# A change to a kernel

A Trainium2 kernel in raw Bass. Each change is traced through the code before it is run; then its result is given, and at the end why.

## The inputs

From the reference program:

~~~python
D_MODEL = 1024
BATCH = 1
SEQ = 2048
DEPTH = 1
EPS = 1e-6
NEG_INF = -1e30
ATTN_HEADS = 8
ATTN_KV_HEADS = 2
ATTN_HEAD_DIM = 64
ATTN_WIDTH = ATTN_HEADS * ATTN_HEAD_DIM
ATTN_KV_WIDTH = ATTN_KV_HEADS * ATTN_HEAD_DIM
WINDOW = 128
BLOCK = 128
NUM_BUCKETS = 32
MAX_DISTANCE = 128
GLA_HEADS = 4
GLA_KEY_DIM = 64
GLA_VALUE_DIM = 128
GLA_KEY_WIDTH = GLA_HEADS * GLA_KEY_DIM
GLA_WIDTH = GLA_HEADS * GLA_VALUE_DIM
GLA_GATE_RANK = 16
GLA_GATE_NORMALIZER = 16.0
GLA_CHUNK = 64
MIX_WIDTH = ATTN_WIDTH + GLA_WIDTH
SPLIT_SIZES = (ATTN_WIDTH, ATTN_KV_WIDTH, ATTN_KV_WIDTH, ATTN_WIDTH,
               GLA_KEY_WIDTH, GLA_KEY_WIDTH, GLA_WIDTH, GLA_WIDTH, GLA_GATE_RANK)
N_IN = sum(SPLIT_SIZES)
kernel_name = "hybrid_swa_sink_gla_parallel_heads"
_drawn_inputs = setup_inputs
def setup_inputs(seed: int = 0) -> dict:
    key = jax.random.key(seed)
    ks = jax.random.split(key, 11)
    nrm = jax.random.normal
    return {
        "x": nrm(ks[0], (BATCH, SEQ, D_MODEL), jnp.float32),
        "norm_gain": 1.0 + 0.01 * nrm(ks[1], (DEPTH, D_MODEL), jnp.float32),
        "w_in": nrm(ks[2], (DEPTH, D_MODEL, N_IN), jnp.float32) * D_MODEL ** -0.5,
        "w_gate_up": nrm(ks[3], (DEPTH, GLA_GATE_RANK, GLA_KEY_WIDTH), jnp.float32) * GLA_GATE_RANK ** -0.5,
        "b_gate": 0.1 * nrm(ks[4], (DEPTH, GLA_KEY_WIDTH), jnp.float32),
        "rel_bias": 0.1 * nrm(ks[5], (NUM_BUCKETS, ATTN_HEADS), jnp.float32),
        "sinks": 0.5 * nrm(ks[6], (DEPTH, ATTN_HEADS), jnp.float32),
        "gla_norm_gain": 1.0 + 0.01 * nrm(ks[7], (DEPTH, GLA_VALUE_DIM), jnp.float32),
        "w_out": nrm(ks[8], (DEPTH, MIX_WIDTH, D_MODEL), jnp.float32) * MIX_WIDTH ** -0.5,
        "final_norm_gain": 1.0 + 0.01 * nrm(ks[9], (D_MODEL,), jnp.float32),
    }
def setup_inputs(seed=0):
    import zlib
    import numpy as np
    out = dict(_drawn_inputs(seed))
    spreads = {}
    factors = {'norm_gain': 6.528,
     'b_gate': 3.321,
     'rel_bias': 8.0,
     'sinks': 8.0,
     'gla_norm_gain': 8.0,
     'final_norm_gain': 5.703}
    for name, (base, spread) in spreads.items():
        noise = np.random.default_rng([zlib.crc32(name.encode()), seed]).standard_normal(out[name].shape)
        drawn = base * np.exp(spread * noise) if base else spread * noise
        out[name] = __import__('jax').numpy.asarray(drawn.astype(out[name].dtype))
    for name, factor in factors.items():
        out[name] = (out[name] * factor).astype(out[name].dtype)
    return out
~~~

## The kernel

This version passes the check below. Parts that the changes do not touch are left out, as marked.

~~~python
from contextlib import ExitStack
import numpy as np
import concourse.bass as bass
from concourse import mybir
F32 = mybir.dt.float32
F32R = mybir.dt.float32r
BF16 = mybir.dt.bfloat16
ALU = mybir.AluOpType
ACT = mybir.ActivationFunctionType
P = 128
D = 1024
S = 2048
T = S // P
KT = D // P
# ... lines 15 to 20 left out
GH, GK, GV, GR, GC = 4, 64, 128, 16, 64
# ... lines 22 to 29 left out
N_IN = C_R + GR
HALF = KT // 2
NW = 512
G_ZA, G_ZG, G_KV, G_Q, G_QK, G_V, G_OUT0, G_OUT1 = range(8)
# ... lines 34 to 51 left out
def a_filled(t, k):
    return 9 * t + (k - 3)
def a_bank(k):
# ... lines 55 to 66 stand in the diff
    if isinstance(t, int) and t == T:
        return 4 * t - 4 + g
    return 4 * t + (g - 2)
def acc_prior(t, g):
    if isinstance(t, int) and t == 0:
        return 0
    if isinstance(t, int) and t == T:
        return 2 * t + (g - 4) // 2
    return 2 * t + (g // 2 - 1)
def is_t(t, n):
    return isinstance(t, int) and t == n
def steps(eng, body):
    body(0, 0)
    body(1, 1)
    with eng.Fori(2, T - 2, 2) as t:
# ... lines 82 to 85 left out
def hybrid_block(nc, x, norm_gain, w_in, w_gate_up, b_gate, rel_bias, sinks, gla_norm_gain, w_out,
                 final_norm_gain, out):
    x_t = x.rearrange("o (t p) d -> (o t) p d", p=P)
    out_t = out.rearrange("o (t p) d -> (o t) p d", p=P)
# ... lines 90 to 95 stand in the diff
            return ctx.enter_context(nc.sbuf_tensor(name, shape, dt))
        def bank(name):
            return ctx.enter_context(nc.psum_tensor(name, [P, 512], F32))
        def sem(name):
            return ctx.enter_context(nc.semaphore(name))
        w_block = [sb(f"w_block{i}", [P, 2, KT, NW], F32R) for i in range(3)]
        xb = sb("xb", [P, 2, D])
        ht = sb("ht", [P, 2, 2, KT, P], F32R)
# ... lines 104 to 106 left out
        stage_r = sb("stage_r", [P, KT, GR])
        ident = sb("ident", [P, P])
# ... lines 109 to 115 left out
        w_r = sb("w_r", [P, KT, 2 * GR], F32R)
        r_t = sb("r_t", [2 * GR + 1, P])
        w_up = sb("w_up", [2 * GR + 1, GKW])
# ... lines 119 to 128 left out
        x_loaded = [sem(f"x_loaded{i}") for i in range(2)]
# ... lines 130 to 145 left out
        ss_ready = sem("ss_ready")
        ms_ready = sem("ms_ready")
# ... lines 148 to 153 stand in the diff
            eng.sem_inc(held, 1)
        def square_x(act, n, slot, loads):
            act.wait_ge(x_loaded[slot], loads)
            nc.scalar.activation(junk[:], xb[:, slot, :], ACT.Square,
                                 accum_out=ss[:, slot:slot + 1]).then_inc(ss_ready, 1)
        def rstd_x(pool, n, slot):
            pool.wait_ge(ss_ready, n + 1)
            hold(pool)
            nc.gpsimd.tensor_scalar(ms[:, slot:slot + 1], ss[:, slot:slot + 1], 1.0 / D, EPS,
                                    ALU.mult, ALU.add).then_inc(ms_ready, 1)
            pool.wait_ge(ms_ready, n + 1)
            nc.gpsimd.tensor_tensor(rstd[:, slot:slot + 1], ms[:, slot:slot + 1], half[:, 0:1],
                                    ALU.pow).then_inc(rstd_ready, 1)
        def scale_x(dve, n, slot):
            dve.wait_ge(rstd_ready, n + 1)
            nc.vector.tensor_scalar(xb[:, slot, :], xb[:, slot, :], rstd[:, slot:slot + 1], None,
                                    ALU.mult).then_inc(h_ready, 1)
        def raw_pair(g, i):
            if g == G_OUT1:
                return raw_out[:, i % 2]
            return raw_w[:, i]
        def load_raw(sp, g, i):
            c0, n = G_COLS[g]
            if g == G_OUT1:
# ... lines 178 to 201 left out
        def split_hi(act, g, kts):
            for kt in kts:
                raw, dst, gain = split_views(g, kt)
                if g >= G_QK and kt == 0:
                    act.wait_ge(acc_filled, 4 * T - (3, 2, 0, 0)[g - G_QK])
                if g == G_OUT1 and kt == 0:
                    act.wait_ge(w_lo, split_count(G_OUT0, KT - 1))
                if g == G_OUT1:
                    act.wait_ge(raw_out_loaded[(kt // 2) % 2], 32 * (kt // 4 + 1))
                else:
                    act.wait_ge(raw_loaded[kt // 2], 32 * (g + 1))
                nc.scalar.activation(dst[:, 0], raw, ACT.Copy, scale=gain).then_inc(w_hi, 1)
        def split_lo(dve, g, kts):
            for kt in kts:
                raw, dst, gain = split_views(g, kt)
                dve.wait_ge(w_hi, split_count(g, kt))
                nc.vector.scalar_tensor_tensor(out=dst[:, 1], in0=raw, scalar=gain, in1=dst[:, 0].bitcast(F32),
                                               op0=ALU.mult, op1=ALU.subtract).then_inc(w_lo, 1)
        def split_r_hi():
            nc.scalar.wait_ge(raw_r_loaded, 16)
            for kt in range(KT):
                nc.scalar.activation(w_r[:, kt, 0:GR], stage_r[:, kt, :], ACT.Copy,
                                     scale=gain_col[:, kt:kt + 1]).then_inc(w_r_hi, 1)
        def split_r_lo():
            for kt in range(KT):
                nc.vector.wait_ge(w_r_hi, kt + 1)
# ... lines 228 to 233 stand in the diff
        oa = bank("oa")
        with ExitStack() as pa:
# ... lines 236 to 252 left out
            acc_filled = sem("acc_filled")
            acc_drained = [sem(f"acc_drained{i}") for i in range(2)]
            tp_filled = sem("tp_filled")
# ... lines 256 to 276 left out
            def a_data(eng, t, k):
                eng.wait_ge(tp_drained[a_bank(k)], a_prior(t, k) + 1)
        with ExitStack() as pb:
# ... lines 280 to 284 left out
            mix_t = sbb("mix_t", [P, 2, KT, P], F32R)
# ... lines 286 to 310 left out
            rb = tp[2]
# ... lines 312 to 317 left out
            b_acc_filled = sem("b_acc_filled")
            b_acc_drained = [sem(f"b_acc_drained{i}") for i in range(2)]
            b_tp_filled = sem("b_tp_filled")
            b_tp_drained = [sem(f"b_tp_drained{i}") for i in range(2)]
            r_filled = sem("r_filled")
            rt_copied = sem("rt_copied")
# ... lines 324 to 344 left out
            mix_hi = sem("mix_hi")
# ... lines 346 to 356 left out
            def b_data(eng, t, k):
                eng.wait_ge(b_tp_drained[k % 2], b_prior(t, k) + 1)
# ... lines 359 to 361 left out
        with nc.Block() as block:
            @block.sync
            def _(sp):
                sp.dma_start(xb[:, 0, :], x_t[0]).then_inc(x_loaded[0], 16)
# ... lines 366 to 369 left out
                sp.dma_start(xb[:, 1, :], x_t[1]).then_inc(x_loaded[1], 16)
# ... lines 371 to 375 left out
                sp.dma_start(w_up[0:GR, :], w_gate_up[0]).then_inc(const_loaded, 16)
                sp.dma_start(w_up[GR:2 * GR, :], w_gate_up[0]).then_inc(const_loaded, 16)
                sp.dma_start(w_up[2 * GR:, :], b_gate).then_inc(const_loaded, 16)
                for g in (G_ZG, G_KV, G_Q):
# ... lines 380 to 388 left out
                sp.wait_ge(tp_filled, 2)
                sp.dma_start(xb[:, 0, :], x_t[2]).then_inc(x_loaded[0], 16)
                sp.dma_start(stage_r[:], w_in_k[:, :, C_R:N_IN]).then_inc(raw_r_loaded, 16)
# ... lines 392 to 397 stand in the diff
                    if not (isinstance(t, int) and t == 0):
# ... lines 399 to 407 stand in the diff
                    step(t, 0, t + 3)
# ... lines 409 to 416 left out
                for i in range(2):
                    load_raw(sp, G_OUT1, i)
# ... lines 419 to 421 left out
                sp.dma_start(yb[:, 0, :], x_t[0]).then_inc(y_loaded[0], 16)
                sp.dma_start(gain_row[:], final_norm_gain.partition_broadcast(P))\
                  .then_inc(gain_loaded_b, 16)
                sp.wait_ge(mixa_stored, 16 * T)
# ... lines 426 to 431 stand in the diff
                        sp.dma_start(out_t[t - 2], yb[:, p, :]).then_inc(out_stored[p], 16)
                    if is_t(t, T):
                        return
                    if not is_t(t, 0):
                        settle(sp)
                        sp.wait_ge(b_tp_filled, b_filled(t, 1))
                        sp.dma_start(mix[:], mix_dram[t]).then_inc(mix_loaded, 16)
                        if not is_t(t, 1):
# ... lines 440 to 457 stand in the diff
                sp.dma_start(out_t[T - 1], yb[:, (T - 1) % 2, :]).then_inc(out_stored[(T - 1) % 2], 16)
# ... lines 459 to 461 left out
            def _(pool):
                nc.gpsimd.memset(half[:], -0.5).then_inc(const_set, 1)
                nc.gpsimd.memset(ident[:], 0.0).then_inc(ident_set, 1)
                pool.wait_ge(ident_set, 1)
                nc.gpsimd.affine_select(out=ident[:], in_=ident[:], compare_op=ALU.not_equal,
                                        fill=1.0, base=0, pattern=[[-1, P]],
                                        channel_multiplier=1).then_inc(ident_set, 1)
                nc.gpsimd.memset(r_t[:], 1.0).then_inc(const_set, 1)
# ... lines 470 to 473 left out
                rstd_x(pool, 0, 0)
# ... lines 475 to 484 left out
                def step(t, p):
                    first = isinstance(t, int) and t == 0
                    tail = isinstance(t, int) and t == T
                    if not tail:
                        rstd_x(pool, t + 1, 1 - p)
# ... lines 490 to 492 left out
                        if not (isinstance(t, int) and t < 2):
# ... lines 494 to 504 left out
                    if not tail:
                        pool.wait_ge(rec_ready, 4 * t + 4)
                        pool.wait_ge(acc_drained[1], 2 * t + 1)
                        if not (isinstance(t, int) and t < 2):
# ... lines 509 to 519 left out
                def step(t, p):
                    if not is_t(t, 0):
                        pool.wait_ge(at_copied, t)
                        hold(pool)
                        nc.gpsimd.affine_select(
                            out=a_t[:], in_=a_t[:], compare_op=ALU.is_ge, fill=0.0, base=0,
# ... lines 526 to 533 stand in the diff
                        nc.gpsimd.tensor_scalar(ms4[:], ss4[:], 1.0 / GV, EPS, ALU.mult, ALU.add)\
                            .then_inc(ms4_ready, 1)
# ... lines 536 to 554 left out
            def _(act):
                nc.scalar.preload_act_table_set("natural_log_exp_and_others")
# ... lines 557 to 562 stand in the diff
                                         ACT.Copy).then_inc(h_hi, 1)
                split_hi(act, G_ZA, range(2))
                for j in range(2):
                    act.wait_ge(tp_filled, j + 1)
                    nc.scalar.activation(ht[:, 0, 0, HALF * j:HALF * j + HALF, :],
                                         tp[j][:, :].rearrange("p (k c) -> p k c", c=P),
                                         ACT.Copy).then_inc(h_hi, 1)
                split_hi(act, G_ZA, range(2, KT))
                split_hi(act, G_ZG, range(KT))
                def step(t, p):
                    first = isinstance(t, int) and t == 0
                    second = isinstance(t, int) and t == 1
                    tail = isinstance(t, int) and t == T
                    cols = P if second else 2 * P
                    if not tail:
                        square_x(act, t + 1, 1 - p, 8 * t + (16 if p == 0 else 24))
                    if not first:
                        act.wait_ge(tp_filled, a_filled(t, 0))
                        nc.scalar.activation(q2t[:, 0:4, :], tp[a_bank(0)][:, :].rearrange(
                            "p (h c) -> p h c", c=P), ACT.Copy).then_inc(tp_drained[a_bank(0)], 1)
                    def exp_z(j):
                        act.wait_ge(acc_filled, 4 * t + (j + 1))
# ... lines 585 to 588 left out
                        nc.scalar.activation(ez[:, 2 + j, :], acc[j][:, :], ACT.Copy)\
# ... lines 590 to 596 left out
                    def probs_t_out(j):
                        act.wait_ge(tp_filled, a_filled(t, 2 + j))
                        b = a_bank(2 + j)
                        src = tp[b][:, :].rearrange("p (h s c) -> p h s c", h=2, s=2)
                        nc.scalar.activation(probs_t[:, 2 * j:2 * j + 2, 0:cols // P, :], src[:, :, 0:cols // P, :],
                                             ACT.Copy).then_inc(tp_drained[b], 1)
                    last = isinstance(t, int) and t == T - 1
                    if not tail:
                        exp_z(0)
                    if first:
                        split_hi(act, G_KV, range(KT))
                    if last:
                        split_hi(act, G_QK, range(2))
                    if tail:
                        split_hi(act, G_V, range(4, 8))
                    if not first:
                        exps(0)
                    if last:
                        split_hi(act, G_QK, range(2, 4))
# ... lines 616 to 622 left out
                    if first:
                        split_hi(act, G_Q, range(KT))
                    if not first:
                        probs_t_out(2)
                    if last:
                        split_hi(act, G_QK, range(4, 8))
                    if not tail:
                        h_part_hi(t, 0, 1 - p)
                        h_part_hi(t, 1, 1 - p)
                        act.wait_ge(tp_filled, a_filled(t, 8))
                        nc.scalar.activation(k2t[:, :, p, :, :], tp[a_bank(8)][:, :].rearrange(
                            "p (s h c) -> p s h c", s=2, h=AKV), ACT.Copy)\
                            .then_inc(tp_drained[a_bank(8)], 1)
                        act.wait_ge(acc_filled, 4 * t + 4)
                        if not first:
                            act.wait_ge(tp_filled, a_filled(t, 1))
                        nc.scalar.activation(q2[:, :, 0:AD], acc[1][:, :].rearrange(
                            "p (h d) -> p h d", d=AD), ACT.Copy, scale=AD ** -0.5).then_inc(q_hi, 1)
                    if is_t(t, T - 2):
                        split_r_hi()
                    if last:
                        split_hi(act, G_V, range(4))
                steps(act, step)
                pass_a_done(act)
                def hi_part(t, k, dst, counter):
                    act.wait_ge(b_tp_filled, b_filled(t, k))
                    nc.scalar.activation(dst, tp[k % 2][:, :].rearrange("p (k c) -> p k c", c=P),
                                         ACT.Copy).then_inc(counter, 1)
                def square_y(t, p):
# ... lines 652 to 671 stand in the diff
                            "p (j c) -> p j c", c=P), ACT.Copy)
# ... lines 673 to 679 stand in the diff
                                             scale=GK ** -0.5)
                        nc.scalar.activation(qk[:, GKW:], acc[0][:, GKW:], ACT.Copy)\
                            .then_inc(b_acc_drained[0], 1)
                        act.wait_ge(r_filled, 2 * t + 2)
                        if not first:
                            act.wait_ge(ls_ready, t)
                        y = rb[:, 256:512]
                        nc.scalar.activation(l_b[:], y, ACT.Abs).then_inc(l_ready, 1)
                        act.wait_ge(l_ready, 3 * t + 1)
# ... lines 689 to 695 stand in the diff
                        nc.scalar.activation(fexp[:], fsum[:], ACT.Exp, scale=1.0 / GATE_NORM)\
                            .then_inc(fexp_ready, 1)
                    if not first:
                        act.wait_ge(o_filled, t)
                        if not is_t(t, 1):
# ... lines 701 to 704 left out
                    if not tail:
# ... lines 706 to 708 left out
                        nc.scalar.activation(e_dn[:], bb, ACT.Exp, scale=-1.0 / GATE_NORM)\
# ... lines 710 to 724 stand in the diff
                square_y(T + 1, 1)
            @block.vector
            def _(dve):
                nc.vector.memset(line, NEG).then_inc(line_set, 1)
                nc.vector.memset(zline, 0.0).then_inc(line_set, 1)
                scale_x(dve, 0, 0)
                dve.wait_ge(ident_set, 2)
                nc.vector.tensor_copy(ident_r[:], ident[:]).then_inc(ident_set, 1)
                split_lo(dve, G_ZA, range(2))
                for j in range(2):
                    dve.wait_ge(h_hi, j + 1)
                    nc.vector.tensor_tensor(ht[:, 0, 1, HALF * j:HALF * j + HALF, :],
                                            tp[j][:, :].rearrange("p (k c) -> p k c", c=P),
                                            ht[:, 0, 0, HALF * j:HALF * j + HALF, :].bitcast(F32),
                                            ALU.subtract).then_inc(tp_drained[j], 1)
                split_lo(dve, G_ZA, range(2, KT))
                split_lo(dve, G_ZG, range(KT))
                def step(t, p):
                    first = isinstance(t, int) and t == 0
                    second = isinstance(t, int) and t == 1
                    tail = isinstance(t, int) and t == T
# ... lines 746 to 761 left out
                    def recip(j, c):
                        dve.wait_ge(e1_ready, 2 * t + (j + 1))
                        nc.vector.reciprocal(ez[:, j, 256 * c:256 * c + 256],
                                             ez[:, j, 256 * c:256 * c + 256]).then_inc(rec_ready, 1)
                    def probs_t_out(j):
                        dve.wait_ge(tp_filled, a_filled(t, 2 + j))
                        b = a_bank(2 + j)
                        src = tp[b][:, :].rearrange("p (h s c) -> p h s c", h=2, s=2)
                        nc.vector.tensor_copy(probs_t[:, 2 * j:2 * j + 2, 0:cols // P, :],
                                              src[:, :, 0:cols // P, :]).then_inc(tp_drained[b], 1)
                    if not tail:
                        scale_x(dve, t + 1, 1 - p)
                    last_tile = isinstance(t, int) and t == T - 1
                    if first:
                        split_lo(dve, G_KV, range(KT))
                        split_lo(dve, G_Q, range(KT))
                    if not first:
                        dve.wait_ge(tp_filled, a_filled(t, 1))
                        nc.vector.tensor_copy(q2t[:, 4:8, :], tp[a_bank(1)][:, :].rearrange(
                            "p (h c) -> p h c", c=P)).then_inc(tp_drained[a_bank(1)], 1)
                        if tail:
                            split_lo(dve, G_V, range(4, 6))
# ... lines 784 to 786 left out
                    if last_tile:
                        split_lo(dve, G_QK, range(2))
                    if tail:
                        split_lo(dve, G_V, range(6, 8))
                    if not (first or tail):
                        recip(0, 0)
# ... lines 793 to 796 left out
                    if last_tile:
                        split_lo(dve, G_QK, range(2, 4))
                    if not (first or tail):
                        recip(0, 1)
# ... lines 801 to 808 left out
                    if last_tile:
                        split_lo(dve, G_QK, range(4, 8))
                    if not tail:
                        if not first:
                            recip(1, 0)
                        dve.wait_ge(acc_filled, 4 * t + 3)
                        if not first:
                            dve.wait_ge(tp_filled, a_filled(t, 0))
# ... lines 817 to 835 left out
                    if not tail:
                        for k in range(2):
                            dve.wait_ge(h_hi, 2 * t + (3 + k))
                            nc.vector.tensor_tensor(
                                ht[:, 1 - p, 1, HALF * k:HALF * k + HALF, :],
                                tp[a_bank(6 + k)][:, :].rearrange("p (k c) -> p k c", c=P),
                                ht[:, 1 - p, 0, HALF * k:HALF * k + HALF, :].bitcast(F32),
                                ALU.subtract).then_inc(tp_drained[a_bank(6 + k)], 1)
# ... lines 844 to 857 stand in the diff
                        split_lo(dve, G_V, range(4))
# ... lines 859 to 861 left out
                def lo_part(t, k, dst, hi, counter, count):
                    dve.wait_ge(counter, count)
                    nc.vector.tensor_tensor(dst, tp[k % 2][:, :].rearrange("p (k c) -> p k c", c=P),
                                            hi.bitcast(F32), ALU.subtract).then_inc(b_tp_drained[k % 2], 1)
                def finish(t, p):
                    if is_t(t, 2):
                        dve.wait_ge(gain_loaded_b, 16)
                    dve.wait_ge(rsy_ready, t - 1)
                    nc.vector.scalar_tensor_tensor(out=yb[:, p, :], in0=yb[:, p, :], scalar=rsy[:, p:p + 1],
                                                   in1=gain_row[:], op0=ALU.mult, op1=ALU.mult)\
# ... lines 872 to 879 stand in the diff
                        dve.wait_ge(u_filled, t)
                        dve.wait_ge(state_ready, 2 * t)
# ... lines 882 to 889 stand in the diff
                                                       in1=l_b[:], op0=ALU.min, op1=ALU.subtract)\
# ... lines 891 to 901 left out
                            .then_inc(fsum_ready, 1)
# ... lines 903 to 910 stand in the diff
                        if not first:
                            dve.wait_ge(x_state, t)
# ... lines 913 to 918 stand in the diff
                            last = nc.vector.tensor_tensor(mix_g[:, o], o_b[o], mix_g[:, o], ALU.mult)
                        last.then_inc(mix_ready, 1)
                        lo_part(t, 1, mix_t[:, 1, HALF:KT, :], mix_t[:, 0, HALF:KT, :], mix_hi, 2 * t)
                    if not tail:
                        dve.wait_ge(decay_ready, t + 1)
                        dve.wait_ge(b_tp_filled, b_filled(t, 2))
                        nc.vector.tensor_tensor(q_dec[:], tp[0][:, 0:2 * P].rearrange(
# ... lines 926 to 936 stand in the diff
                        for g in range(2):
                            dve.wait_ge(b_acc_filled, acc_use(t, 2 + g) + 1)
# ... lines 939 to 946 left out
            def _(pe):
                def h_transposes(t, k, slot, xslot):
                    b = a_bank(6 + k)
                    for c in range(4):
                        kt = HALF * k + c
                        last = nc.tensor.transpose(tp[b][:, c * P:(c + 1) * P],
                                                   xb[:, xslot, kt * P:(kt + 1) * P], ident[:])
                    last.then_inc(tp_filled, 1)
                def project_b(b, g, p, kts, unsplit):
                    for kt in kts:
                        if unsplit:
                            pe.wait_ge(w_lo, split_count(g, kt))
                        for i, (a, w) in enumerate(((0, 0), (0, 1), (1, 0))):
                            last = nc.tensor.matmul(acc[b][:, :], ht[:, p, a, kt, :],
                                                    w_home[g][:, w, kt, :],
                                                    start=(kt == 0 and i == 0), stop=(kt == KT - 1 and i == 2))
                    if KT - 1 in kts:
                        last.then_inc(b_acc_filled, 1)
                def project_r(p):
                    for kt in range(KT):
                        for s in range(2):
                            last = nc.tensor.matmul(rb[0:2 * GR, 0:P], w_r[:, kt, :], ht[:, p, s, kt, :],
                                                    start=(kt == 0 and s == 0), stop=(kt == KT - 1 and s == 1))
                    last.then_inc(r_filled, 1)
                pe.wait_ge(ident_set, 2)
                pe.wait_ge(h_ready, 1)
                for j in range(2):
                    for c in range(4):
                        kt = HALF * j + c
                        last = nc.tensor.transpose(tp[j][:, c * P:(c + 1) * P],
                                                   xb[:, 0, kt * P:(kt + 1) * P], ident[:])
                    last.then_inc(tp_filled, 1)
                def step(t, p):
                    first = isinstance(t, int) and t == 0
                    second = isinstance(t, int) and t == 1
                    tail = isinstance(t, int) and t == T
                    def project(g, halves):
                        b, n = g % 2, G_COLS[g][1]
                        if 0 in halves and not (first and g < 2):
                            pe.wait_ge(acc_drained[b], 2 * t + g // 2)
                        for half_ in halves:
                            for kt in range(HALF * half_, HALF * half_ + HALF):
                                if first:
                                    pe.wait_ge(w_lo, split_count(g, kt))
                                hi, lo = ht[:, p, 0, kt, :], ht[:, p, 1, kt, :]
                                for i, (a, w) in enumerate(((hi, 0), (hi, 1), (lo, 0))):
                                    last = nc.tensor.matmul(acc[b][:, 0:n], a, w_home[g][:, w, kt, :],
                                                            start=(kt == 0 and i == 0),
                                                            stop=(kt == KT - 1 and i == 2))
                        if 1 in halves:
                            last.then_inc(acc_filled, 1)
                    def q_transposes(k):
# ... lines 999 to 1004 left out
                        last.then_inc(tp_filled, 1)
# ... lines 1006 to 1021 left out
                    def probs_transposes(j):
# ... lines 1023 to 1029 left out
                        last.then_inc(tp_filled, 1)
                    def attend(h0):
# ... lines 1032 to 1035 left out
                        for h in range(h0, h0 + 4):
                            if h % 2 == 0:
                                a_data(pe, t, 2 + h // 2)
# ... lines 1039 to 1045 left out
                    if tail:
                        for k in range(2):
                            a_data(pe, t - 1, 6 + k)
# ... lines 1049 to 1071 left out
                    else:
                        for k in range(2):
                            a_data(pe, t - 1, 6 + k)
                    project(G_ZA, (0,))
# ... lines 1076 to 1078 left out
                    project(G_ZA, (1,))
                    if not first:
                        scores(0)
                    project(G_ZG, (0,))
                    if not first:
                        scores(4)
                    project(G_ZG, (1,))
# ... lines 1086 to 1088 left out
                    project(G_KV, (0,))
# ... lines 1090 to 1093 left out
                    project(G_KV, (1,))
                    if not first:
                        attend(4)
                    pe.wait_ge(h_ready, t + 2)
# ... lines 1098 to 1104 stand in the diff
                        for h in range(AKV):
                            last = nc.tensor.matmul(
                                tp[a_bank(8)][:, (2 * s + h) * P:(2 * s + h + 1) * P],
# ... lines 1108 to 1118 stand in the diff
                    def output(g, kts):
                        if 0 in kts:
                            acc_free(2 + g)
                        for kt in kts:
                            if second:
                                pe.wait_ge(w_lo, split_count(G_OUT0 + g, kt))
                            for i, (a, w) in enumerate(((0, 0), (0, 1), (1, 0))):
                                last = nc.tensor.matmul(acc[g][:, :], mix_t[:, a, kt, :],
# ... lines 1127 to 1129 left out
                        if KT - 1 in kts:
                            last.then_inc(b_acc_filled, 1)
                    def mix_transposes():
                        tp_free(0)
                        pe.wait_ge(mix_loaded, 16 * t)
                        for c in range(HALF):
                            last = nc.tensor.transpose(tp[0][:, c * P:(c + 1) * P],
# ... lines 1137 to 1143 stand in the diff
                        for b in range(3):
# ... lines 1145 to 1155 stand in the diff
                            pe.wait_ge(x_state, t - 1)
                            pe.wait_ge(at_copied, t - 1)
# ... lines 1158 to 1164 left out
                    if not (first or tail):
# ... lines 1166 to 1172 stand in the diff
                            rows = slice(GK * (h % 2), GK * (h % 2) + GK)
# ... lines 1174 to 1180 left out
                    if not tail:
                        pe.wait_ge(rt_copied, t + 1)
                        for j in range(2):
                            last = nc.tensor.matmul(rb[:, 256 + j * P:256 + (j + 1) * P],
                                                    w_up[:, j * P:(j + 1) * P], r_t[:],
# ... lines 1186 to 1193 stand in the diff
                        pe.wait_ge(state_ready, 2 * t)
# ... lines 1195 to 1204 left out
                        else:
                            mix_transposes()
# ... lines 1207 to 1209 left out
                    if not first:
                        tp_free(1)
                        pe.wait_ge(mix_ready, t)
                        for c in range(HALF):
                            last = nc.tensor.transpose(tp[1][:, c * P:(c + 1) * P],
                                                       mix[:, AW + c * P:AW + (c + 1) * P], ident[:])
                        last.then_inc(b_tp_filled, 1)
                    if not tail:
                        tp_free(2)
                        acc_data(pe, t, 0)
                        for c in range(4):
                            last = nc.tensor.transpose(tp[0][:, c * P:(c + 1) * P],
                                                       qk[:, c * P:(c + 1) * P], ident[:])
                        last.then_inc(b_tp_filled, 1)
# ... lines 1224 to 1246 stand in the diff
                        last.then_inc(b_tp_filled, 1)
# ... lines 1248 to 1252 left out
def kernel(**inputs):
# ... lines 1254 to 1259 left out
    for name in _INS:
        a = _np.ascontiguousarray(inputs[name])
        arrays[f"in_{name}_dram"] = a
        args.append(nc.dram_tensor(f"in_{name}_dram", a.shape, _mybir.dt.from_np(a.dtype),
                                   kind="ExternalInput").ap())
    args.append(nc.dram_tensor("out_0_dram", (1, S, D), F32, kind="ExternalOutput").ap())
# ... lines 1266 to 1268 left out
~~~

## The check

Each version is built for the chip and then run in the instruction-level simulator with its race detector on. The run must end, and the outputs must be finite and agree with the reference within bounds. A version can fail by a data race, a semaphore race, a deadlock, NaN or inf, wrong values, a read of memory that it has not written, or a refusal by the build. The simulator fills memory that was never written with NaN and refuses most reads of bytes that still belong to an earlier tile. The race detector takes semaphore waits and drains, with what follows from them, as order. Queue order serves between TensorE's matmuls and transposes, except in the row-tile case below; on another engine it does not order a compute instruction's write after an earlier compute instruction's read, whatever the distance. It also counts as data races, when nothing orders them, two engines on one PSUM bank and 32-partition quadrant, reads included; two matmuls from different row tiles of one tiling mode into one bank and quadrant; and two Pool instructions in which different Q7 cores both read or both write the same 16 partitions, the cores being counted from each operand's start partition. A wait on an engine's compute instruction covers its earlier compute instructions. Most reads of SBUF or PSUM bytes last written under another tensor's name are refused, padding included.

## Change 1, to the kernel above

~~~diff
--- before.py
+++ after.py
@@ -55,12 +55,10 @@
     return (k + 2) % 3
 def a_prior(t, k):
     return 3 * t + (k - 4) // 3
-def b_short(t, k):
-    return isinstance(t, int) and (t == T or (t == T - 1 and k == 5))
 def b_filled(t, k):
-    return 6 * t + (k - (3 if b_short(t, k) else 1))
+    return 4 * t + (k - 1)
 def b_prior(t, k):
-    return 3 * t + (k // 2 - (2 if b_short(t, k) else 1))
+    return 2 * t + (k // 2 - 1)
 def acc_use(t, g):
     if isinstance(t, int) and t == 0:
         return g
@@ -90,6 +88,7 @@
     w_in_k = w_in.rearrange("l (k p) n -> (l p) k n", p=P)
     w_out_k = w_out.rearrange("l (k p) n -> (l p) k n", p=P)
     mix_dram = nc.dram_tensor("mix_scratch", (T, P, D), F32).ap()
+    ht_dram = nc.dram_tensor("ht_scratch", (T, P, 2 * KT * P), F32).ap()
     line_dram = nc.dram_tensor("bias_lines", (AH, P, 3 * P), F32)
     with ExitStack() as ctx:
         def sb(name, shape, dt=F32):
@@ -148,6 +147,8 @@
         rstd_ready = sem("rstd_ready")
         h_ready = sem("h_ready")
         h_hi = sem("h_hi")
+        ht_stored = sem("ht_stored")
+        ht_loaded = [sem(f"ht_loaded{i}") for i in range(2)]
         def settle(eng):
             eng.wait_ge(ident_set, 2)
         def hold(eng):
@@ -228,6 +229,8 @@
                 nc.vector.scalar_tensor_tensor(
                     out=w_r[:, kt, GR:], in0=stage_r[:, kt, :], scalar=gain_col[:, kt:kt + 1],
                     in1=w_r[:, kt, 0:GR].bitcast(F32), op0=ALU.mult, op1=ALU.subtract).then_inc(w_r_lo, 1)
+        def ht_bytes(slot):
+            return ht[:, slot].rearrange("p s k c -> p (s k c)").bitcast(F32)
         acc = [bank(f"acc{i}") for i in range(2)]
         tp = [bank(f"tp{i}") for i in range(3)]
         sc = [bank(f"sc{i}") for i in range(2)]
@@ -392,6 +395,10 @@
                 for i in range(HALF):
                     load_raw(sp, G_QK, i)
                 def step(t, p, index):
+                    if not is_t(t, 0):
+                        settle(sp)
+                        a_data(sp, t - 1, 7)
+                        sp.dma_start(ht_dram[t], ht_bytes(p)).then_inc(ht_stored, 16)
                     settle(sp)
                     sp.wait_ge(gate_ready, 2 * t + 2)
                     sp.dma_start(mix_dram[t, :, AW:D], gate_g[:, p, :]).then_inc(gate_stored, 16)
@@ -399,9 +406,10 @@
                         settle(sp)
                         sp.wait_ge(mixa_ready, t)
                         sp.dma_start(mix_dram[t - 1, :, 0:AW], mixa[:, 1 - p, :]).then_inc(mixa_stored, 16)
-                    settle(sp)
-                    sp.wait_ge(tp_filled, a_filled(t, 7))
-                    sp.dma_start(xb[:, 1 - p, :], x_t[index]).then_inc(x_loaded[1 - p], 16)
+                    if not (isinstance(t, int) and t > T - 3):
+                        settle(sp)
+                        sp.wait_ge(tp_filled, a_filled(t, 7))
+                        sp.dma_start(xb[:, 1 - p, :], x_t[index]).then_inc(x_loaded[1 - p], 16)
                 step(0, 0, 3)
                 step(1, 1, 4)
                 with sp.Fori(2, T - 4, 2) as t:
@@ -426,6 +434,14 @@
                 sp.wait_ge(gate_stored, 16 * T)
                 sp.dma_start(mix[:], mix_dram[0]).then_inc(mix_loaded, 16)
                 def step(t, p):
+                    if not (isinstance(t, int) and t >= T - 1):
+                        if is_t(t, 0):
+                            sp.wait_ge(ht_stored, 16 * (T - 1))
+                            sp.wait_ge(acc_filled, 4 * T)
+                        else:
+                            settle(sp)
+                            sp.wait_ge(b_acc_filled, acc_use(t - 1, 1) + 1)
+                        sp.dma_start(ht_bytes(1 - p), ht_dram[t + 1]).then_inc(ht_loaded[1 - p], 16)
                     if not (isinstance(t, int) and t < 2):
                         settle(sp)
                         sp.wait_ge(y_scaled, t - 1)
@@ -440,18 +456,14 @@
                             settle(sp)
                             sp.wait_ge(out_stored[p], 8 * t if p == 0 else 8 * t - 8)
                         sp.dma_start(yb[:, p, :], x_t[t]).then_inc(y_loaded[p], 16)
-                    if not (isinstance(t, int) and t > T - 4):
-                        settle(sp)
-                        sp.wait_ge(b_tp_filled, b_filled(t, 4))
-                        sp.dma_start(xb[:, 1 - p, :], x_t[t + 3]).then_inc(x_loaded[1 - p], 16)
                 step(0, 0)
                 for i in range(2, HALF):
                     load_raw(sp, G_OUT1, i)
                 step(1, 1)
-                with sp.Fori(2, T - 4, 2) as t:
+                with sp.Fori(2, T - 2, 2) as t:
                     step(t, 0)
                     step(t + 1, 1)
-                for t in range(T - 4, T + 1):
+                for t in range(T - 2, T + 1):
                     step(t, t % 2)
                 settle(sp)
                 sp.wait_ge(y_scaled, T)
@@ -526,8 +538,6 @@
                             pattern=[[0, 2], [0, 2], [1, P]], channel_multiplier=-1).then_inc(at_masked, 1)
                     if not (isinstance(t, int) and t < 2):
                         scale_y(t, p)
-                    if not (isinstance(t, int) and t >= T - 1):
-                        rstd_x(pool, t + (T + 1), 1 - p)
                     if not is_t(t, 0):
                         pool.wait_ge(ss4_ready, 4 * t)
                         hold(pool)
@@ -557,6 +567,8 @@
                 square_x(act, 0, 0, 16)
                 act.wait_ge(gain_loaded, 16)
                 def h_part_hi(t, k, slot):
+                    if k == 0 and not (isinstance(t, int) and t < 2):
+                        act.wait_ge(ht_stored, 16 * t - 16)
                     act.wait_ge(tp_filled, a_filled(t, 6 + k))
                     nc.scalar.activation(ht[:, slot, 0, HALF * k:HALF * k + HALF, :],
                                          tp[a_bank(6 + k)][:, :].rearrange("p (k c) -> p k c", c=P),
@@ -652,20 +664,16 @@
                     act.wait_ge(b_acc_drained[1], acc_prior(t - 1, 3) + 1)
                     nc.scalar.activation(junk_y[:], yb[:, p, :], ACT.Square,
                                          accum_out=ssy[:, p:p + 1]).then_inc(ssy_ready, 1)
-                def r_out(t):
-                    act.wait_ge(r_filled, 2 * t + 1)
-                    nc.scalar.activation(r_t[0:2 * GR, :], rb[0:2 * GR, 0:P], ACT.Copy)\
-                        .then_inc(rt_copied, 1)
                 def step(t, p):
                     first, tail = is_t(t, 0), is_t(t, T)
+                    if tail:
+                        hi_part(t, 0, mix_t[:, 0, 0:HALF, :], mix_hi)
                     if not (isinstance(t, int) and t < 2):
                         square_y(t, p)
-                    if first:
-                        r_out(t)
-                    if not (isinstance(t, int) and t >= T - 1):
-                        square_x(act, t + (T + 1), 1 - p, 8 * t + 8 * T + (16 if p == 0 else 24))
-                    if not (first or tail):
-                        r_out(t)
+                    if not tail:
+                        act.wait_ge(r_filled, 2 * t + 1)
+                        nc.scalar.activation(r_t[0:2 * GR, :], rb[0:2 * GR, 0:P], ACT.Copy)\
+                            .then_inc(rt_copied, 1)
                     if not first:
                         act.wait_ge(at_filled, t)
                         nc.scalar.activation(a_t[:, 0, :, :], at[0][:, 0:2 * P].rearrange(
@@ -673,7 +681,7 @@
                         nc.scalar.activation(a_t[:, 1, :, :], at[1][:, 0:2 * P].rearrange(
                             "p (j c) -> p j c", c=P), ACT.Copy).then_inc(at_copied, 1)
                     if is_t(t, 1):
-                        split_hi(act, G_OUT1, range(KT))
+                        split_hi(act, G_OUT1, range(HALF))
                     if not tail:
                         act.wait_ge(b_acc_filled, acc_use(t, 0) + 1)
                         nc.scalar.activation(qk[:, 0:GKW], acc[0][:, 0:GKW], ACT.Copy,
@@ -689,7 +697,7 @@
                         nc.scalar.activation(l_b[:], l_b[:], ACT.Exp, scale=-1.0).then_inc(l_ready, 1)
                         act.wait_ge(l_ready, 3 * t + 2)
                         nc.scalar.activation(l_b[:], l_b[:], ACT.Ln, bias=1.0).then_inc(l_ready, 1)
-                    if not first:
+                    if not (first or tail):
                         hi_part(t, 0, mix_t[:, 0, 0:HALF, :], mix_hi)
                     if not tail:
                         act.wait_ge(fsum_ready, t + 1)
@@ -710,15 +718,14 @@
                             .then_inc(decay_ready, 1)
                         act.wait_ge(b_acc_filled, acc_use(t, 1) + 1)
                         nc.scalar.activation(vb[:], acc[1][:, :], ACT.Copy).then_inc(b_acc_drained[1], 1)
+                    if is_t(t, 1):
+                        split_hi(act, G_OUT1, range(HALF, KT))
                     if not first:
                         hi_part(t, 1, mix_t[:, 0, HALF:KT, :], mix_hi)
-                    if not (isinstance(t, int) and t >= T - 1):
-                        for k in range(2):
-                            hi_part(t, 3 + k, ht[:, 1 - p, 0, HALF * k:HALF * k + HALF, :], h_hi)
                     if first:
                         split_hi(act, G_OUT0, range(KT))
                     if not tail:
-                        act.wait_ge(b_tp_filled, b_filled(t, 5))
+                        act.wait_ge(b_tp_filled, b_filled(t, 3))
                         nc.scalar.activation(k_tok[:], tp[1][:, 0:2 * P].rearrange(
                             "p (j c) -> p j c", c=P), ACT.Copy).then_inc(b_tp_drained[1], 1)
                 steps(act, step)
@@ -844,14 +851,17 @@
                         if first:
                             recip(0, 0)
                             recip(0, 1)
-                            recip(1, 0)
-                        recip(1, 1)
+                        else:
+                            recip(1, 1)
                         dve.wait_ge(q_hi, t + 1)
                         nc.vector.scalar_tensor_tensor(
                             out=q2[:, :, AD:2 * AD],
                             in0=acc[1][:, :].rearrange("p (h d) -> p h d", d=AD), scalar=AD ** -0.5,
                             in1=q2[:, :, 0:AD].bitcast(F32), op0=ALU.mult, op1=ALU.subtract)\
                             .then_inc(acc_drained[1], 1)
+                    if first:
+                        recip(1, 0)
+                        recip(1, 1)
                     if is_t(t, T - 2):
                         split_r_lo()
                     if last_tile:
@@ -872,8 +882,8 @@
                         .then_inc(y_scaled, 1)
                 def step(t, p):
                     first, tail = is_t(t, 0), is_t(t, T)
-                    if not (isinstance(t, int) and t >= T - 1):
-                        scale_x(dve, t + (T + 1), 1 - p)
+                    if tail:
+                        lo_part(t, 0, mix_t[:, 1, 0:HALF, :], mix_t[:, 0, 0:HALF, :], mix_hi, 2 * t - 1)
                     if not (isinstance(t, int) and t < 2):
                         finish(t, p)
                     if not (first or tail):
@@ -882,8 +892,6 @@
                         if is_t(t, 1):
                             split_lo(dve, G_OUT1, range(HALF))
                         nc.vector.tensor_tensor(state_x[:], u_b, state[:], ALU.add).then_inc(x_state, 1)
-                        if is_t(t, 1):
-                            split_lo(dve, G_OUT1, range(HALF, KT))
                     if not tail:
                         dve.wait_ge(l_ready, 3 * t + 3)
                         nc.vector.scalar_tensor_tensor(out=ls_b[:], in0=rb[:, 256:512], scalar=0.0,
@@ -903,8 +911,9 @@
                         nc.vector.tensor_tensor(b_b[:, :, 0, :], b_b[:, :, 0, :],
                                                 bl[:, p, :, 0:1].to_broadcast((P, 2, GC)),
                                                 ALU.subtract).then_inc(b_mid, 1)
-                    if not first:
+                    if not (first or tail):
                         lo_part(t, 0, mix_t[:, 1, 0:HALF, :], mix_t[:, 0, 0:HALF, :], mix_hi, 2 * t - 1)
+                    if not first:
                         dve.wait_ge(o_filled, t)
                     if not tail:
                         dve.wait_ge(fexp_ready, t + 1)
@@ -913,6 +922,8 @@
                         for j in range(2):
                             nc.vector.tensor_scalar(state[:, j, :], state_x[:, j, :], fexp[:, j:j + 1], None,
                                                     ALU.mult).then_inc(state_ready, 1)
+                    if is_t(t, 1):
+                        split_lo(dve, G_OUT1, range(HALF, KT))
                     if not first:
                         dve.wait_ge(mixg_scaled, t)
                         for o in range(2):
@@ -926,11 +937,6 @@
                             "p (j c) -> p j c", c=P), e_up[:], ALU.mult)
                         nc.vector.tensor_tensor(k_dec[:], tp[0][:, 2 * P:4 * P].rearrange(
                             "p (j c) -> p j c", c=P), e_dn[:], ALU.mult).then_inc(b_tp_drained[0], 1)
-                    if not (isinstance(t, int) and t >= T - 1):
-                        for k in range(2):
-                            lo_part(t, 3 + k, ht[:, 1 - p, 1, HALF * k:HALF * k + HALF, :],
-                                    ht[:, 1 - p, 0, HALF * k:HALF * k + HALF, :], h_hi,
-                                    2 * t + (2 * T + 3 + k))
                     if first:
                         split_lo(dve, G_OUT0, range(KT))
                     if not first:
@@ -1098,7 +1104,7 @@
                     for k in range(2):
                         pe.wait_ge(tp_drained[a_bank(6 + k)], a_prior(t, 6 + k))
                         h_transposes(t, k, 1 - p, 1 - p)
-                    project(G_Q, (0,))
+                    project(G_Q, (0, 1) if first else (0,))
                     pe.wait_ge(tp_drained[a_bank(8)], a_prior(t, 8))
                     pe.wait_ge(acc_drained[0], 2 * t + 2)
                     for s in range(2):
@@ -1108,11 +1114,11 @@
                                 k2[:, s, h, :, :].rearrange("p c d -> p (c d)"), ident_r[:],
                                 start=True, stop=True)
                     last.then_inc(tp_filled, 1)
-                    project(G_Q, (1,))
+                    if not first:
+                        project(G_Q, (1,))
                 steps(pe, step)
                 def step(t, p):
                     first, second, tail = is_t(t, 0), is_t(t, 1), is_t(t, T)
-                    last_prep = isinstance(t, int) and t >= T - 1
                     def acc_free(g):
                         if not (first or (second and acc_prior(t, g) < 1)):
                             pe.wait_ge(b_acc_drained[g % 2], acc_prior(t, g))
@@ -1137,7 +1143,7 @@
                                                        mix[:, c * P:(c + 1) * P], ident[:])
                         last.then_inc(b_tp_filled, 1)
                     def tp_free(k):
-                        if not (first and k < 4):
+                        if not (first and k >= 2):
                             pe.wait_ge(b_tp_drained[k % 2], b_prior(t, k))
                     if first:
                         pe.wait_ge(mixa_ready, T)
@@ -1145,11 +1151,12 @@
                             pe.wait_ge(tp_drained[b], 3 * T + (1, 1, 0)[b])
                     if not tail:
                         if not first:
-                            for k in range(2):
-                                b_data(pe, t - 1, 3 + k)
+                            pe.wait_ge(ht_loaded[p], 8 * t + (0 if p == 0 else 8))
                         if not first:
                             pe.wait_ge(ls_ready, t)
                             project_r(p)
+                    if tail:
+                        mix_transposes()
                     if not first:
                         b_data(pe, t - 1, 2)
                         if not second:
@@ -1166,7 +1173,7 @@
                         acc_free(0)
                         project_b(0, G_QK, p, range(HALF), False)
                     if not (first or tail):
-                        b_data(pe, t - 1, 5)
+                        b_data(pe, t - 1, 3)
                         acc_data(pe, t - 1, 1)
                         pe.wait_ge(at_copied, t)
                         for h in range(GH):
@@ -1186,8 +1193,7 @@
                                                     start=True, stop=True)
                         last.then_inc(r_filled, 1)
                     if tail:
-                        mix_transposes()
-                        pe.wait_ge(b_tp_drained[0], b_prior(t, 0) + 1)
+                        b_data(pe, t, 0)
                         output(0, range(HALF))
                     if not first:
                         pe.wait_ge(at_masked, t)
@@ -1224,23 +1230,11 @@
                     if not (first or tail):
                         b_data(pe, t, 0)
                         output(0, range(HALF))
-                    if not last_prep:
-                        pe.wait_ge(h_ready, t + (T + 2))
-                        for k in range(2):
-                            tp_free(3 + k)
-                            for c in range(HALF):
-                                kt = HALF * k + c
-                                last = nc.tensor.transpose(tp[(3 + k) % 2][:, c * P:(c + 1) * P],
-                                                           xb[:, 1 - p, kt * P:(kt + 1) * P], ident[:])
-                            last.then_inc(b_tp_filled, 1)
                     if not first:
                         b_data(pe, t, 1)
                         output(0, range(HALF, KT))
                     if not tail:
-                        if last_prep:
-                            b_data(pe, t, 1)
-                        else:
-                            tp_free(5)
+                        tp_free(3)
                         b_data(pe, t, 2)
                         for j in range(2):
                             last = nc.tensor.transpose(tp[1][:, j * P:(j + 1) * P], k_dec[:, j, :], ident[:])
~~~

### Trace

1. Hunks in order.
- `b_filled` becomes `4*t+(k-1)`, `b_prior` becomes `2*t+(k//2-1)`; `b_short` goes.
- New DRAM `ht_dram` (T, P, 2048) F32; semaphores `ht_stored`, `ht_loaded[0..1]`; view `ht_bytes(slot)` of `ht` as F32.
- SP pass A: stores `ht[:, p]` to `ht_dram[t]` for t≥1; `xb` reload dropped for t>13.
- SP pass B: loads `ht_dram[t+1]` into slot `1-p` for t<15; `xb` reload removed; loop bounds widened.
- Pool pass B: `rstd_x` removed.
- ACT: `h_part_hi` waits `ht_stored`; pass B loses `square_x` and the ht `hi_part`s; `G_OUT1` split in halves; tail `hi_part(t,0)` moved up; index 5 becomes 3.
- DVE: first-step `recip` order; pass B loses `scale_x` and the ht `lo_part`s; same moves as ACT.
- PE: `project(G_Q)` whole at t=0; pass B loses the h transposes, waits `ht_loaded[p]`; `tp_free` guard; tail `mix_transposes` moved up.

2. DMA operands. `ht_bytes` is `.bitcast(F32)` and `ht_dram` is F32, so both DMAs are F32 to F32 from SP. The Trainium skill, "DMA: Bandwidth & Descriptors", says a float32r destination always casts and needs GpSimd; the bitcast avoids that. Whether the build accepts F32R matmul reads of bytes a DMA wrote as F32, the Trainium skill does not say. The row is 2·8·128·4 = 8 KiB, contiguous. The tensor name stays `ht`.

3. Is the store ordered after its writers? PE fills `tp_filled` twice in the prologue, then at t=0 for k=6,7,8: `a_filled(0,6)`=3, 4, 5. `a_bank(6,7,8)` = 2,0,1. `a_data(sp,t-1,7)` waits `tp_drained[0] >= 3(t-1)+2`; at t=1 that is 2: the prologue drain, then DVE's lo subtract for k=1 of step 0. That DVE wait covers its k=0 subtract, and both followed `h_hi` waits. Slot `1-p` of step t-1 is slot p of step t. At t=15 the count is 44, DVE's step-14 lo. The writers are covered.

4. Is the slot overwritten before the store has read it? Store n (tile n, slot n%2) is issued at SP steps 1..15, provided the left-out tail of SP's pass A still calls `step` up to 15 (the wait `gate_stored >= 16*T` implies 16 steps). ACT step t writes tile t+1 into the slot of tile t-1 and waits `ht_stored >= 16t-16`, which is t-1 stores: t=2 gives 16, t=3 gives 32, t=15 gives 224. The counts match. t=1 overwrites tile 0, which is never stored.

5. Can `ht_stored >= 16(t-1)` be met by other increments? All stores share one semaphore. Store t is issued at SP step t after only these waits: step t-1's `gate_ready >= 2t`, `mixa_ready >= t-1`, up to t=14 `tp_filled >= a_filled(t-1,7)`, before store 15 the `w_lo` waits of `load_raw(sp, G_V, i)`, and `a_data(sp,t-1,7)`. These follow ACT's step t-1 `h_part_hi`, which waited for `16(t-2)`: store t-2. None of them covers store t-1. Take t=2:
- Store 1 is issued after DVE's step-0 lo.
- ACT step 1 has no `ht_stored` wait (`t < 2`).
- Store 2 is issued after DVE's step-1 lo, with no wait on store 1 by any engine.
- ACT step 2 waits `ht_stored >= 16` late in its step, after `exp_z`, `probs_t_out`. Nothing orders that wait before store 2's issue; by engine order store 2 is issued well before it.

So two DMAs can be in flight on `ht_stored`, and 16 can be made from part of store 1 and part of store 2. The same skill page warns of this: with two DMAs in flight on one semaphore, the later one's engine completions fill the count, and HWDGE completion is not FIFO per issuing engine. `settle(sp)` waits `ident_set >= 2`, long met, and orders nothing here. The intervening `gate_stored` and `mixa_stored` DMAs are not waited on by SP in the printed step. The wait is ambiguous at every t from 2 to 15, and ACT's write to `ht[:, 1]` at step 2 rests on it for the read by store 1.

6. Pass B loads. Step 0 waits `ht_stored >= 240`, the full total, and `acc_filled >= 64`. ACT step 15 writes slot 0 from `xb[:,0]`, loaded with `x_t[16]`? The reload index t+3 is now dropped for t>13; step 13 fills slot 0 with index 16, which the left-out caller must wrap to tile 0, as the tail step of pass A projects tile 0 from slot 0 unloaded. `square_x` at t=15, p=1 waits 8·15+24 = 144 = 9 loads on slot 0: x0, x2, steps 1,3,…,13. Slot 1 at t=14 needs 128 = 8: x1, steps 0,…,12; step 12 is the seventh, giving 8. Both are met. The load into slot 1 follows PE's last projection of tile 15 (`acc_filled` 64) and store 15.
For t≥1, SP waits `b_acc_filled >= acc_use(t-1,1)+1`: t=1 gives 2, t=2 gives 4. For t≥2 that is `project_b` g=1 of step t-1, the last reader of slot `1-p`, after `project_r`; at t=1 `project_r(0)` comes after that `project_b`, and SP's earlier wait `oa_filled >= T` covers it. PE waits `ht_loaded[p]`: t=1 16, t=2 16, t=3 32, t=15 128; slot 1 receives tiles 1,3,…,15, eight loads. One load per slot is in flight at a time, since the next follows PE's use.

7. `b_tp` counts. t=0 fills k=2,3: 1, 2. t=1: k=0..3 give 3..6. t=16: k=0,1 give 63, 64. Drains on bank 0: t=0 k=2 gives 1; `b_prior(1,0)`=1, `b_data(1,0)`=2, `b_prior(1,2)`=2, `b_data(1,2)`=3. Bank 1: `k_tok` at t=0 gives 1 = `b_data(0,3)`; `tp_free(3)` at t=1 waits 2, the k=1 lo. Tail: `tp_free(0)` waits 31, `b_data(16,0)` 32. All consistent.

8. Removed blocks. With `scale_x`, `square_x`, `rstd_x` go waits on `rstd_ready`, `x_loaded`, `ss_ready`; their buffers `xb`, `junk`, `ss`, `ms` and `rstd` are unused in pass B. `mix_t` hi writes follow `b_tp_filled`, which follows PE's earlier `output` reads in TensorE order. Tail `hi_part(16,0)` needs fill 63, which PE now gives early, after `mix_loaded >= 256`; no cycle.

9. `G_OUT1` halves at t=1. ACT's kt 4..7 wait `raw_out_loaded` 64, loaded by SP before its step 1; DVE's second half precedes `mix_ready`, ACT's precedes `hi_part(1,1)` and follows `vb`. PE's `project_b` g=1 position is left out; printed lines show no cycle. In pass A t=0, `project(G_Q,(0,1))` needs only `w_lo` and `acc_drained[1] >= 1`, Pool-side waits stay `rec_ready >= 4`, reached later.

10. Weighing. Counts in pass B close. The first fault met is ACT's step-2 wait `ht_stored >= 16`, with stores 1 and 2 unordered on one semaphore; the structure holds on every schedule. It should be reported as a semaphore race; a data race on `ht[:, 1]` is the second reading of the same spot, and a build refusal over F32R bytes is a lesser possibility.

Verdict before the run: it fails with a semaphore race (chance of passing: 14 in 100).

### Result

The version failed with a semaphore race.

~~~text
SemaphoreRace: Activation (I-975) waits for semaphore $127 ht_stored >= 16, which can be met by SP (I-139) (incremented it to 16) and also by SP (I-166) (incremented it to 32): on hardware the wait may pass after either.
~~~

## Trying a fix

Step 5 of the trace found this fault. `I-975` is ACT's `act.wait_ge(ht_stored, 16 * t - 16)` at t = 2; `I-139` is store 1, which brings `ht_stored` to 16, and `I-166` is store 2, which brings it to 32 without waiting for store 1.

~~~diff
--- before.py
+++ after.py
@@ -399,4 +399,6 @@
                         settle(sp)
                         a_data(sp, t - 1, 7)
+                        if not is_t(t, 1):
+                            sp.wait_ge(ht_stored, 16 * t - 16)
                         sp.dma_start(ht_dram[t], ht_bytes(p)).then_inc(ht_stored, 16)
                     settle(sp)
~~~

SP now issues store t only after the 16 * t - 16 of the earlier stores, so its increments follow those that ACT's wait counts, for every t from 2 to 15. The pass B total stays 240. The new wait needs only stores already issued, so it adds no cycle. `ht_loaded` has one load per slot in flight. The remaining risk is a second fault in the moved pass B blocks, whose surroundings are partly left out. Chance of passing: 77 in 100.

The patched version passed the check.

The pass confirms that the order of the stores was the fault; the patched version was not run on a chip. SP's new wait puts store t after the completion of store t - 1, which cures the fault with more order than needed: two stores that read different slots of `ht` can no longer overlap, and SP's later DMAs wait too. The removal of the pass B blocks and the spill through `ht_dram` stay.

## Why change 1 failed

An increment that a `wait_ge` did not count is safe when it is ordered after that wait or after the increments that it counted; store 2 was ordered after neither. The Trainium skill, "DMA: Bandwidth & Descriptors", says why: completion is not FIFO per issuing engine. Before the change no DMA read `ht`, and PE's queue order with `tp_filled` kept ACT off a slot in use. A chip is exposed too: if store 1 lags while increments of store 2 fill the count, ACT overwrites `ht[:, 1]` while it is still being read (not run).

The trace in hindsight. Step 5 decided it, and its range, t from 2 to 15, holds too: t=1 has no wait, and at t=15 ACT asks for 224 of 240 while store 15 was issued with no wait that covers store 14. Its phrase "by engine order store 2 is issued well before it" says too much: SP and ACT are two engines, and the two events are only unordered.

Steps 4, 6 and 9 rested on left-out lines (SP's tail steps, the wrapped index, PE's `project_b` position). The patched version keeps the F32 view of `ht`, so the build doubt of step 2 is settled for the build and the simulator, not for a chip.

To carry over. When a change adds a stream of DMAs on one semaphore and a wait below the final total, check that the increments which that wait does not count are ordered after the wait, or after the increments that it counts. Where they are not, add that order or give each in-flight slot its own semaphore, provided that the slot's next DMA is ordered after the wait for its last one.
